# A change to a kernel

A Trainium2 kernel in raw Bass. Each change is traced through the code before it is run; then its result is given, and at the end why.

## The inputs

From the reference program:

~~~python
D_MODEL = 1024
BATCH = 1
SEQ = 256
DEPTH = 2
GRID_W = 64
CTX_LEN = 256
EPS = 1e-6
N_MOD = 6
DN_QK_HEADS = 8
DN_V_HEADS = 16
DN_HEAD_DIM = 128
DN_REP = DN_V_HEADS // DN_QK_HEADS
DN_KEY_W = DN_QK_HEADS * DN_HEAD_DIM
DN_VAL_W = DN_V_HEADS * DN_HEAD_DIM
DN_CONV_W = 2 * DN_KEY_W + DN_VAL_W
DN_IN_W = DN_CONV_W + DN_VAL_W + 4 * DN_V_HEADS
DN_CONV = 5
DN_CHUNK = 64
ATT_Q_HEADS = 8
ATT_KV_HEADS = 2
ATT_GROUP = ATT_Q_HEADS // ATT_KV_HEADS
ATT_HEAD_DIM = 128
ATT_Q_W = ATT_Q_HEADS * ATT_HEAD_DIM
ATT_KV_W = ATT_KV_HEADS * ATT_HEAD_DIM
ATT_IN_W = ATT_Q_W + 2 * ATT_KV_W
ATT_BLOCK = 128
ROPE_THETA = 10000.0
PEER_HEADS = 8
PEER_N_KEYS = 128
PEER_N_EXPERTS = PEER_N_KEYS * PEER_N_KEYS
PEER_QUERY_DIM = 256
PEER_HALF = PEER_QUERY_DIM // 2
PEER_TOPK = 16
PEER_TOKEN_BLOCK = 128
N_DN_LAYERS = (DEPTH + 1) // 2
N_ATT_LAYERS = DEPTH // 2
N_EVEN = (DEPTH + 1) // 2
N_ODD = DEPTH // 2
A_GROUPS = 4
A_CHUNK = 128
A_WIDTH = D_MODEL // 2
B_HEADS = 8
D_FF = 2816
def setup_inputs(seed=0):
    out = dict(first_inputs(seed))
    for name, value in second_inputs(seed + 1).items():
        if name != "x":
            out[name + "_2"] = value
    return out
def setup_inputs(seed=0):
    import zlib
    import numpy as np
    out = dict(_drawn_inputs(seed))
    spreads = {}
    factors = {'norm1_g': 5.161,
     'norm2_g': 4.017,
     'dn_norm_g': 6.973,
     'att_qn_g': 8.0,
     'att_kn_g': 8.0,
     'ev_q_norm_2': 8.0,
     'ev_k_norm_2': 8.0,
     'ev_v_norm_2': 3.838,
     'od_a_re_2': 64.0,
     'od_a_im_2': 18.418,
     'od_log_dt_2': 20.508,
     'od_b_re_2': 31.416,
     'od_b_im_2': 30.04,
     'od_c_re_2': 31.424,
     'od_c_im_2': 31.088,
     'ffn_conv_b_2': 3.439}
    for name, (base, spread) in spreads.items():
        noise = np.random.default_rng([zlib.crc32(name.encode()), seed]).standard_normal(out[name].shape)
        drawn = base * np.exp(spread * noise) if base else spread * noise
        out[name] = jnp.asarray(drawn.astype(out[name].dtype))
    for name, factor in factors.items():
        out[name] = (out[name] * factor).astype(out[name].dtype)
    return out
~~~

## The kernel

This version passes the check below. Parts that the changes do not touch are left out, as marked.

~~~python
import itertools
from contextlib import ExitStack
import numpy as np
import concourse.bass as bass
import concourse.mybir as mybir
F32 = mybir.dt.float32
BF16 = mybir.dt.bfloat16
U32 = mybir.dt.uint32
ALU = mybir.AluOpType
ACT = mybir.ActivationFunctionType
AX = mybir.AxisListType.X
MUL, ADD, SUB = ALU.mult, ALU.add, ALU.subtract
# ... lines 13 to 36 left out
    off, at = {}, 0
# ... lines 38 to 46 left out
    def up(self, name=None):
        self.n += self.step
        if name is not None:
            self.values[name] = self.n
        return self.sem, self.step
    def now(self):
        return self.sem, self.n
    def at(self, name):
        return self.sem, self.values[name] if self.total else 1
# ... lines 56 to 64 left out
        self.bufs, self.landed = bufs, landed
# ... lines 66 to 89 left out
        self.banks = [psum[:, b, :] for b in range(8)]
# ... lines 91 to 98 left out
        self.arena = self.tensor("arena", self.arena_n)
# ... lines 100 to 105 left out
    def lane(self, name):
        return self.count(name, 16)
# ... lines 108 to 118 left out
    def al3(self, a, b, c):
        return self.al(a * b * c).rearrange("p (a b c) -> p a b c", a=a, b=b)
# ... lines 121 to 129 left out
class Stage:
    def __init__(self, k, name):
        self.k, self.name = k, name
        self.P, self.V, self.S, self.G = (k.count(f"{n}_{name}") for n in ("pe", "dve", "act", "pool"))
        self.before = k.stages[-1] if k.stages else None
# ... lines 135 to 155 left out
    def sp(self, e):
        pass
    def turn(self, e, out, in_):
        n = in_.shape[0]
        return e.transpose(out, in_, self.k.const("ident")[0:n, 0:n])
def load_block(k, e, key, W, k0, nk, n0, nw):
    src = W[k0 * 128:(k0 + nk) * 128, n0:n0 + nw].rearrange("(k p) n -> p k n", p=128)
    k.ring.load(e, key, lambda a: a[:, 0:nk * nw].rearrange("p (k n) -> p k n", k=nk), src)
class TokenProj:
    def __init__(self, st, name, hT, KC, W, N, ntile, done, banks=None, base=0):
        self.st, self.name, self.hT, self.KC, self.W, self.N = st, name, hT, KC, W, N
        self.ntile, self.done, self.base = ntile, done, base
        self.banks = list(range(8)) if banks is None else banks
    def cols(self):
        return [(n0, min(512, self.N - n0)) for n0 in range(0, self.N, 512)]
    def rows(self):
        return [(k0, min(4, self.KC - k0)) for k0 in range(0, self.KC, 4)]
    def bank(self, t, n0):
# ... lines 174 to 183 stand in the diff
            for k0, nk in self.rows():
                key = (self.st.name, self.name, n0, k0)
# ... lines 186 to 201 left out
class FeatureProj:
    def __init__(self, st, name, hT, KC, W, N, nt, done, banks, base=0):
        self.st, self.name, self.hT, self.KC, self.W, self.N = st, name, hT, KC, W, N
        self.nt, self.done, self.banks, self.base = nt, done, banks, base
# ... lines 206 to 209 left out
    def sp(self, e):
        for n0 in range(0, self.N, 256):
            load_block(self.st.k, e, (self.st.name, self.name, n0), self.W, 0, self.KC, self.base + n0, 256)
    def pe(self, e, between=None):
        ring, P, nb = self.st.k.ring, self.st.P, len(self.banks)
        for n0 in range(0, self.N, 256):
# ... lines 216 to 233 left out
        self.st, self.tiles, self.hT, self.A, self.B = st, tiles, hT, A, B
# ... lines 235 to 245 left out
        st, S = self.st, self.st.S
# ... lines 247 to 256 left out
        st, S = self.st, self.st.S
# ... lines 258 to 268 left out
        st, V = self.st, self.st.V
# ... lines 270 to 284 left out
        st, V = self.st, self.st.V
# ... lines 286 to 300 left out
        st = self.st
# ... lines 302 to 306 left out
        st = self.st
# ... lines 308 to 319 left out
    def __init__(self, st, name, pieces, banks=(0, 1, 2, 3)):
        self.st, self.name, self.banks = st, name, banks
        self.groups = []
        for src, dst, marks in pieces:
# ... lines 324 to 335 left out
        for g, (src, dst, m, marks) in enumerate(self.groups):
# ... lines 337 to 344 left out
        src, dst, m, marks = self.groups[g]
# ... lines 346 to 360 left out
        self.rows = k.al(128)
# ... lines 362 to 369 left out
    def sp(self, e):
        i = self.k.i
        for n, (name, l) in enumerate(VECS):
            src = i[name] if l is None else i[name][l]
            e.dma_start(self.rows[8 * n:8 * n + 8, :], src.rearrange("(k p) -> k p", p=128)).then_inc(*self.lv.up())
        e.dma_start(self.rows[88:89, :], i["dn_norm_g"]).then_inc(*self.lv.up())
        e.dma_start(self.rows[89:93, :], i["ev_b_spatial_2"][0]).then_inc(*self.lv.up("v"))
# ... lines 377 to 384 left out
    for k0 in (0, 4):
        src = k.i["ada_w"][l][k0 * 128:(k0 + 4) * 128, n * 512:(n + 1) * 512].rearrange("(k p) n -> p k n", p=128)
        ring.load(e, (key, l, n, k0), lambda a: a.rearrange("p (k n) -> p k n", k=4), src)
def pe_ada_rows(st, e, ring, key, l, n, bank, mark):
    for k0 in (0, 4):
# ... lines 390 to 400 left out
        k.gates = [k.lane(f"gates{l}_stored") for l in range(2)]
# ... lines 402 to 404 left out
        self.rows, self.bias, self.bcol = k.al(2048), k.al(128), k.al(16)
        self.lb = k.lane("ada_bias_landed")
    def sp(self, e):
        for n in range(4):
            ada_rows(self.k, e, self.ring, "ada", 0, n)
# ... lines 410 to 419 left out
        k, P, V = self.k, self.P, self.V
# ... lines 421 to 439 left out
        k, V = self.k, self.V
# ... lines 441 to 455 left out
class DeltaNet(Stage):
    def __init__(self, k):
        super().__init__(k, "dn")
        self.W = k.i["dn_w_in"][0]
        self.hT = k.al2(8, 512)
        self.qT, self.kT, self.kt = k.al2(4, 512), k.al2(4, 512), k.al3(4, 4, 128)
        self.vt = k.al3(4, 8, 128)
        self.O = k.al3(4, 8, 128)
        nl = len(LEVELS)
        self.lev = k.al(2 * nl * 16).bitcast(BF16).rearrange("p (d l m) -> p d l m", d=2, l=nl)
        self.cw = k.al2(32, 5)
        self.al_, self.be, self.g = (k.al3(4, 2, 16) for _ in range(3))
# ... lines 468 to 479 stand in the diff
        self.arows = [k.al(512) for _ in range(4)]
        self.gsum, self.crow, self.id64 = self.arows[3], self.tmp[:, 0:128], k.al(64)
        k.top = work + 6688
# ... lines 483 to 485 left out
        k.top = work
        self.bufs = {(hg, d): [k.al3(1, 4, 128)[:, 0] for _ in range(8)] for hg in range(2) for d in range(2)}
# ... lines 488 to 493 stand in the diff
                           for n, a in ((3, 0), (3, 128), (3, 256), (5, 0))] for ch, b in self.bufs.items()}
        self.blocks = {ch: b[0].rearrange("p h m -> p (h m)").rearrange("p (l h m) -> p l h m", l=4, h=4)
                       for ch, b in self.bufs.items()}
# ... lines 497 to 500 left out
        self.st = k.al2(4, 8)
# ... lines 502 to 505 left out
        self.z = [TokenProj(self, f"z{h}", self.hT, 8, self.W, 1024, 4,
                            lambda t, n0, h=h: self.S.at(("z", h, t, n0)), base=4096 + h * 1024) for h in range(2)]
        self.l_lev, self.l_cw, self.l_alog = k.lane("lev_landed"), k.lane("dnconv_landed"), k.lane("alog_landed")
# ... lines 509 to 514 stand in the diff
        return self.k.banks[j % 3 if j < 12 else j % 4]
    def jobs(self, half):
        return [("q", half * 4 + n, n) for n in range(4)] + [("k", 8 + half * 4 + n, n) for n in range(4)] + \
               [("v", 16 + half * 8 + n, n) for n in range(8)]
    def sp(self, e):
        for k0 in (0, 4):
            load_block(self.k, e, ("dn", "gates", k0), self.W, k0, 4, 6144, 64)
        for half in range(2):
            jobs = self.jobs(half)
            for j in range(0, 16, 2):
                load_block(self.k, e, ("dn", "in", half, j), self.W, 0, 8, jobs[j][1] * 128, 256)
                if half == 0 and j == 0:
# ... lines 527 to 539 stand in the diff
    def pool_bias(self, e, half, m):
        for j, (l, n) in enumerate(self.LATE[half][4 * m:4 * m + 4]):
            e.dma_start(self.gb[m % 2][32 * j:32 * j + 2, :], self.k.i["ada_b"][l][512 * n:512 * n + 512].partition_broadcast(2),
                        ).then_inc(*self.l_gb[m % 2].up(("b", half, m)))
    def pool_store(self, e, half, m):
        e.wait_ge(*self.V.at(("fin", half, m)))
        for j, (l, n) in enumerate(self.LATE[half][4 * m:4 * m + 4]):
            e.dma_start(self.k.vecs_d[l, n // 2][:, n % 2 * 512:n % 2 * 512 + 512], self.gb[m % 2][32 * j:32 * j + 2, :],
                        ).then_inc(*self.k.gates[l].up(("m", m)))
        self.k.gates[half].mark("all")
    def pool_late(self, e, half):
        k, G = self.k, self.G
# ... lines 552 to 574 left out
        k, i, G = self.k, self.k.i, self.G
# ... lines 576 to 586 left out
        for half in range(2):
# ... lines 588 to 597 left out
    def pe(self, e):
        k, P, ring = self.k, self.P, self.k.ring
# ... lines 600 to 608 left out
        for k0 in (0, 4):
            e.wait_ge(*ring.ready(("dn", "gates", k0)))
            ws.append(ring.buf(("dn", "gates", k0))[:, 0:256].rearrange("p (k n) -> p k n", k=4) if ring.slot else None)
        for q in range(4):
            for a in range(2):
                m = e.matmul(k.banks[4][64 * a:64 * a + 64, :], ws[a][:, q, :], self.hT[:, 4 * a + q, :], start=q == 0, stop=q == 3,
                             tile_position=(0, 64 * a))
        m.then_inc(*P.up("gp"))
        for k0 in (0, 4):
            ring.free(("dn", "gates", k0), P)
        for half in range(2):
            if half:
                self.meet(e, P, "half")
            for j, (kind, c, n) in enumerate(self.jobs(half)):
# ... lines 623 to 627 left out
                elif j >= 3:
                    e.wait_ge(*self.S.at(("evac", half, j - 3)))
# ... lines 630 to 639 left out
                    self.pe_rows(e, half, j - 1)
                if j < len(self.LATE[half]):
# ... lines 642 to 656 stand in the diff
            for _ in z:
                pass
# ... lines 659 to 700 left out
    def pe_mod(self, e, half, j):
        b = self.k.banks[3]
        if j and j % 4 == 0 and j <= len(self.LATE[half]):
            e.wait_ge(*self.V.at(("arow", half, j - 1)))
            for q in range(4):
                m = e.matmul(b[32 * q:32 * q + 32, :], self.k.const("sel32"), self.arows[q], start=True, stop=True,
                             tile_position=(0, 32 * q))
            m.then_inc(*self.P.up(("fin", half, j // 4 - 1)))
        if half and j == 0:
            e.wait_ge(*self.l_crow.at("c0"))
            self.turn(e, b[:, 0:32], self.crow[0:32, :]).then_inc(*self.P.up("cols0"))
        if half and j == 13:
            e.wait_ge(*self.l_crow.at("c1"))
            e.wait_ge(*self.V.at(("fin", 1, 2)))
            self.turn(e, b[:, 0:64], self.crow[0:64, :]).then_inc(*self.P.up("cols1"))
    def pe_rows(self, e, half, j):
# ... lines 717 to 722 stand in the diff
            e.wait_ge(*self.S.at(("rows", half, j - 4)))
        kind, c, n = self.jobs(half)[j]
        src = self.qT[:, n, :] if kind == "q" else self.cvs[j % 2]
        for t in range(4):
            m = self.turn(e, self.k.banks[4 + j % 4][:, t * 128:(t + 1) * 128], src[:, t * 128:(t + 1) * 128])
        m.then_inc(*self.P.up(("rw", half, j)))
    def pe_keys(self, e, half, n):
        e.wait_ge(*self.V.at(("kts", half)))
        e.wait_ge(*self.S.at(("rows", half, 8 + n)))
# ... lines 732 to 743 left out
    def act(self, e):
        k, S = self.k, self.S
# ... lines 746 to 750 left out
        e.activation(self.sp_, self.g, ACT.Abs, bias=0.0, scale=1.0).then_inc(*S.up())
        e.wait_ge(*S.now())
        e.activation(self.sp_, self.sp_, ACT.Exp, bias=0.0, scale=-1.0).then_inc(*S.up("sp1"))
        e.wait_ge(*self.V.at("sp2"))
        e.activation(self.sp_, self.sp_, ACT.Ln, bias=0.0, scale=1.0).then_inc(*S.up("sp3"))
# ... lines 756 to 758 left out
        for half in range(2):
# ... lines 760 to 762 left out
            for j, (kind, c, n) in enumerate(jobs):
# ... lines 764 to 770 left out
                if j in (13, 15):
                    e.wait_ge(*self.P.at(("kT", half, j - 12)))
                    e.activation(self.kT[:, j - 12, :], k.banks[j - 8], ACT.Copy, bias=0.0, scale=1.0).then_inc(*S.up(("kTe", half, j - 12)))
                if half == 0 and j == 8:
                    e.wait_ge(*self.P.at("sums"))
                    bv = k.banks[6][:, 0:384].rearrange("p (n d w h) -> p n d w h", n=4, d=2, w=3)
# ... lines 777 to 782 stand in the diff
                             bias=0.0, scale=1.0).then_inc(*S.up(("evac", half, j)))
# ... lines 784 to 793 stand in the diff
            e.activation(self.st, self.st, ACT.Sqrt, bias=0.0, scale=1.0).then_inc(*S.up(("osd", half)))
            for n0 in (0, 512):
# ... lines 796 to 803 left out
            for t in range(4):
                e.wait_ge(*self.P.at(("oT", half, t, 4)))
                e.activation(self.oT[:, 4:8, t * 128:(t + 1) * 128], k.banks[t * 2 + 1].rearrange("p (h n) -> p h n", h=4),
                             ACT.Copy, bias=0.0, scale=k.vc[:, 88:89]).then_inc(*S.up(("oT", half)))
    def act_rows(self, e, half, j):
        S = self.S
        kind, c, n = self.jobs(half)[j]
# ... lines 811 to 823 left out
    def dve(self, e):
        k, V = self.k, self.V
# ... lines 826 to 846 left out
        for half in range(2):
# ... lines 848 to 851 left out
            for j, (kind, c, n) in enumerate(self.jobs(half)):
                if half == 0 and j == 8:
# ... lines 854 to 859 stand in the diff
                acc = self.cvs[j % 2].rearrange("p (s t) -> p s t", s=2)
                e.wait_ge(*self.S.at(("evac", half, j)))
                if j >= 2:
                    e.wait_ge(*self.P.at(("rw", half, j - 2)))
# ... lines 864 to 873 left out
            O = self.O
# ... lines 875 to 909 left out
    def place(self, half, ch, i):
        hg, d = ch
        n = ((0, 1, 2, 3) if d == 0 else (1, 0, 3, 2))[i]
        return n, slice(n * 128, (n + 1) * 128), half * 8 + hg * 4
    def near(self):
        out = []
        for other in range(2):
            for b in range(4):
                c = b ^ other
                out.append((slice(32 * b, 32 * b + 32), slice(32 * c, 32 * c + 32), slice(32 * other, 32 * other + 32)))
        for a in range(2):
            out.append((slice(64 * a, 64 * a + 64), slice(64 - 64 * a, 128 - 64 * a), slice(64, 128)))
        return out
# ... lines 923 to 929 left out
    def quarters(self):
        return [slice(32 * b, 32 * b + 32) for b in range(4)]
    def masks(self, d):
        return [self.k.const(n) for n in (("le", "gt") if d == 0 else ("ge", "lt"))]
# ... lines 934 to 955 stand in the diff
        for n in range(4 * self.PHASES + self.LAG):
            if n < 4 * self.PHASES:
# ... lines 958 to 962 left out
    def pe_z_first(self, e, half):
        ring, P, z = self.k.ring, self.P, self.z[half]
        e.wait_ge(*self.V.at((half, 3, self.chains[0], "S")))
        e.wait_ge(*self.V.at((half, 3, self.chains[1], "S")))
        for k0 in (0, 4):
# ... lines 968 to 979 left out
    def pe_chain(self, e, half, pair):
        P, V, S, G = self.P, self.V, self.S, self.G
        wide = lambda a: a.rearrange("p (h n) -> p h n", h=4)
# ... lines 983 to 998 stand in the diff
                    for q in range(2):
                        kq = self.kT[:, ch[0] * 2 + q, n * 128:(n + 1) * 128]
                        m = e.matmul(bv[rows, q, at], kq[:, rows], kq[:, cols], start=True, stop=True, tile_position=(0, rows.start))
                m.then_inc(*P.up(key("kk", ch)))
# ... lines 1003 to 1009 stand in the diff
                m.then_inc(*P.up(key("qk", ch)))
            yield
            for l in range(1, 5):
                for ch in pair:
                    Tc, Pc, Dc, Xc = self.small[ch]
                    X = wide(self.two(ch)[0][:, 256:384])
                    e.wait_ge(*G.at(key(f"lev{l}", ch)))
                    e.wait_ge(*V.at(key(f"P{l - 1}", ch)))
                    for h in range(4):
                        for r in self.quarters():
                            m = e.matmul(X[r, h, :], self.blocks[ch][r, l - 1, h, :], Pc[r, h, :], start=True, stop=True,
                                         tile_position=(r.start, r.start))
# ... lines 1022 to 1033 left out
            for ch in pair if not first else ():
                b1 = self.two(ch)[1]
                St, tok = self.bufs[ch][7].rearrange("p h n -> p (h n)"), self.place(half, ch, i)[1]
# ... lines 1037 to 1045 left out
            for h in range(4):
                for ch in pair:
                    D, Pc, X = self.bufs[ch][1], self.small[ch][1], wide(self.two(ch)[0][:, 256:384])
                    for src, dst in self.corners(5, ch[1]):
                        m = e.matmul(X[dst, h, :], D[src, h, 32:64], Pc[src, h, :], start=True, stop=True,
                                     tile_position=(src.start, dst.start))
# ... lines 1052 to 1100 left out
            for ch in pair:
                Pm, M1 = self.bufs[ch][4], self.bv[ch] if first else self.bufs[ch][6]
                b1 = self.two(ch)[1]
# ... lines 1104 to 1113 left out
            for ch in pair if not first else ():
                b0, tok = self.two(ch)[0], self.place(half, ch, i)[1]
# ... lines 1116 to 1121 left out
            for ch in pair:
                DT, T, b1 = self.bufs[ch][2], self.bufs[ch][3], self.two(ch)[1]
# ... lines 1124 to 1128 left out
            for ch in pair:
                D, T, b0 = self.bufs[ch][1], self.bufs[ch][3], self.two(ch)[0]
                e.wait_ge(*G.at(key("kr", ch)))
                e.wait_ge(*V.at(key("O", ch)))
# ... lines 1133 to 1136 left out
    def keys(self, ch):
        return self.bufs[ch][6].rearrange("p h n -> p (h n)")[:, 0:256].rearrange("p (q n) -> p q n", q=2)
# ... lines 1139 to 1166 stand in the diff
                    e.wait_ge(*P.at(key(f"X{l}", ch)))
                    e.activation(self.small[ch][3], wide(self.two(ch)[0][:, 256:384]), ACT.Copy, bias=0.0,
# ... lines 1169 to 1185 left out
            for ch in pair:
                (src, dst), = self.corners(6, ch[1])
                T, X = self.turned(ch)
                e.wait_ge(*P.at(key("X6", ch)))
                e.activation(T[dst], wide(self.two(ch)[0][:, 256:512])[dst], ACT.Copy, bias=0.0, scale=1.0).then_inc(*S.up())
                e.activation(X[dst], wide(self.two(ch)[0][:, 0:256])[dst], ACT.Copy, bias=0.0, scale=1.0).then_inc(*S.up(key("X6", ch)))
# ... lines 1192 to 1198 left out
            for ch in pair:
                e.wait_ge(*P.at(key("vn", ch)))
# ... lines 1201 to 1208 stand in the diff
        P, V, S, G = self.P, self.V, self.S, self.G
        rep = lambda a: a.unsqueeze(1).to_broadcast([128, 4, 128])
        four = lambda a: a.rearrange("p (h r) n -> p h r n", h=2)
        for i in range(4):
            first = i == 0
# ... lines 1214 to 1233 stand in the diff
                for a, b in ((1, 2), (2, 5)):
                    e.tensor_tensor(self.blocks[ch][:, a - 1:b - 1], Dc.unsqueeze(1).to_broadcast([128, b - a, 4, 32]),
                                    lev[:, a:b].unsqueeze(2).to_broadcast([128, b - a, 4, 32]), MUL).then_inc(*G.up(key(f"lev{a}", ch)))
# ... lines 1237 to 1240 left out
            for ch in pair:
                D, DT = self.bufs[ch][1], self.bufs[ch][2]
                e.tensor_tensor(D[:, :, 32:128], D[:, :, 32:128], beta(ch, 96), MUL).then_inc(*G.up(key("Db", ch)))
                e.wait_ge(*S.at(key("DT", ch)))
                e.tensor_tensor(DT, DT, rep(self.masks(ch[1])[0]), MUL).then_inc(*G.up(key("DTm", ch)))
# ... lines 1246 to 1267 left out
            for ch in pair:
                hg, d = ch
                n, tok, h0 = self.place(half, ch, i)
# ... lines 1271 to 1275 left out
            yield
            yield
# ... lines 1278 to 1287 stand in the diff
            m = j // 4 - 1
            e.wait_ge(*P.at(("fin", half, m)))
            e.wait_ge(*self.l_gb[m % 2].at(("b", half, m)))
            e.tensor_tensor(self.gb[m % 2], b, self.gb[m % 2], ADD).then_inc(*V.up(("fin", half, m)))
# ... lines 1292 to 1304 left out
    def dve_keys(self, e, half, j):
        V, S = self.V, self.S
        if j == 9:
            e.wait_ge(*S.at(("rows", half, 7)))
            for n, ss in enumerate((self.ssq, self.ssk)):
                e.tensor_scalar(ss, ss, 1e-06, None, ADD).then_inc(*V.up(("ssr", half, n)))
        elif j == 10:
# ... lines 1312 to 1316 left out
            for m in range(4):
                e.tensor_tensor(self.kt[:, m], self.kt[:, m], self.ssk[:, m, :].unsqueeze(2).to_broadcast([128, 4, 128]), MUL,
                                ).then_inc(*V.up(("kts", half)))
# ... lines 1320 to 1334 stand in the diff
    def dve_chain(self, e, half, pair):
        P, V, S, G = self.P, self.V, self.S, self.G
# ... lines 1337 to 1340 left out
        for i in range(4):
            first, fresh = i == 0, i in (0, 2)
            key = lambda name, ch: (half, i, ch, name)
# ... lines 1344 to 1353 stand in the diff
                D, kk = self.bufs[ch][1], self.keys(ch)
                n, tok, h0 = self.place(half, ch, i)
# ... lines 1356 to 1358 left out
                e.tensor_tensor(four(Dc), four(D[:, :, 0:32]), sm(kk[:, :, 0:32]), MUL).then_inc(*V.up())
                e.wait_ge(*V.now())
                e.tensor_tensor(Dc, Dc, self.be[:, n, ch[1], h0:h0 + 4].unsqueeze(2).to_broadcast([128, 4, 32]), MUL).then_inc(*V.up(key("Dc", ch)))
                e.wait_ge(*V.now())
                e.tensor_tensor(Tc, Dc, self.lev[:, ch[1], 0].unsqueeze(1).to_broadcast([128, 4, 32]), MUL).then_inc(*V.up())
                e.wait_ge(*V.now())
                e.tensor_tensor(Tc, self.k.const("id32").unsqueeze(1).to_broadcast([128, 4, 32]), Tc, SUB).then_inc(*V.up(key("T0", ch)))
# ... lines 1366 to 1369 left out
            for l in range(1, 5):
# ... lines 1371 to 1378 left out
                if l < 3:
                    D, kk = self.bufs[ch][1], self.keys(ch)
                    e.wait_ge(*G.at(key("Db", ch)))
                    e.tensor_tensor(four(D[:, :, 32:128]), four(D[:, :, 32:128]), sm(kk[:, :, 32:128]), MUL).then_inc(*V.up(key("Dk", ch)))
                else:
                    DT = self.bufs[ch][2]
# ... lines 1385 to 1396 left out
                    e.tensor_tensor(M1, self.bv[ch], M1, SUB).then_inc(*V.up(key("vb", ch)))
# ... lines 1398 to 1405 left out
            for ch in pair:
                gL = self.bufs[ch][0]
                b0, b1 = self.two(ch)
                n = self.place(half, ch, i)[0]
                Ov = self.O[:, n, ch[0] * 4:ch[0] * 4 + 4, :]
                if not first:
                    e.wait_ge(*P.at(key("qS", ch)))
                    e.tensor_tensor(gL, v4(b0), col(self.egc, ch), MUL).then_inc(*V.up())
                    e.wait_ge(*V.now())
                    if fresh:
                        e.wait_ge(*P.at(key("o", ch)))
                        e.tensor_tensor(Ov, gL, v4(b1), ADD).then_inc(*V.up(key("O", ch)))
                    else:
                        e.tensor_tensor(Ov, Ov, gL, ADD).then_inc(*V.up())
                        e.wait_ge(*P.at(key("o", ch)))
                        e.wait_ge(*V.now())
                        e.tensor_tensor(Ov, Ov, v4(b1), ADD).then_inc(*V.up(key("O", ch)))
# ... lines 1423 to 1431 stand in the diff
                b0 = self.two(ch)[0]
                e.wait_ge(*P.at(key("S", ch)))
                if first:
                    e.tensor_copy(St, v4(b0)).then_inc(*V.up(key("S", ch)))
                else:
                    e.tensor_tensor(St, St, col(self.egl, ch), MUL).then_inc(*V.up())
                    e.wait_ge(*V.now())
                    e.tensor_tensor(St, St, v4(b0), ADD).then_inc(*V.up(key("S", ch)))
# ... lines 1440 to 1442 left out
        self.st, self.tiles, self.hT, self.A, self.B = st, tiles, hT, A, B
        self.sq, self.xn, self.var = scr[0], scr[1:3], var
    def act_first(self, e):
        st, S = self.st, self.st.S
# ... lines 1447 to 1459 left out
        st, S = self.st, self.st.S
# ... lines 1461 to 1467 left out
        st, V = self.st, self.st.V
# ... lines 1469 to 1494 left out
        st, v = self.st, self.var[:, n:n + 2]
# ... lines 1496 to 1499 left out
        st = self.st
# ... lines 1501 to 1504 left out
        st = self.st
        e.wait_ge(*st.V.at(("n_x", n)))
        for half in range(2):
# ... lines 1508 to 1569 left out
    def sp(self, e):
        k, l = self.k, self.l
        k.ring.load(e, (self.name, "sk"), lambda a: a.rearrange("p (h d) -> p h d", h=16),
                    k.i["peer_sub_keys"][l].rearrange("h c k d -> k (h c) d"))
        for j in range(0, len(self.jobs), 2):
            load_block(k, e, self.query_key(j), k.i["peer_w_query"][l], 0, 8, self.jobs[j][0] * 128, 256)
        if self.nt > 2:
            self.ahead.sp(e, 0)
            e.wait_ge(*self.V.at(("x", 1)))
            e.dma_start(self.grow, k.vecs_d[l, 5, 1 if self.tiles[2] < 2 else 0].partition_broadcast(128)).then_inc(*self.l_late.up("g"))
            self.ahead.sp(e, 1)
    def pe(self, e):
        k, P, V, S = self.k, self.P, self.V, self.S
        self.enter(e)
        key = (self.name, "sk")
# ... lines 1585 to 1615 left out
        for kind in "qs":
# ... lines 1617 to 1619 left out
        k, P, V, S = self.k, self.P, self.V, self.S
# ... lines 1621 to 1625 left out
        if kind in ("q", "qa", "qb"):
# ... lines 1627 to 1655 left out
        for half in range(2):
# ... lines 1657 to 1660 left out
        k, P, V, S = self.k, self.P, self.V, self.S
# ... lines 1662 to 1679 left out
        k, P, V, S = self.k, self.P, self.V, self.S
# ... lines 1681 to 1719 left out
        for kind in "qs":
# ... lines 1721 to 1723 left out
        k, P, S = self.k, self.P, self.S
# ... lines 1725 to 1739 left out
        for half in range(2):
# ... lines 1741 to 1746 left out
        e.activation(b, b, ACT.Exp, bias=0.0, scale=1.0, accum_out=self.sm[u % 4]).then_inc(*self.S.up(("exp", u)))
# ... lines 1748 to 1767 left out
        k, P, V, S = self.k, self.P, self.V, self.S
# ... lines 1769 to 1804 left out
        V, g = self.V, 16 * u + s
# ... lines 1806 to 1813 left out
        V, S, c = self.V, self.S, slice(2 * q, 2 * q + 2)
# ... lines 1815 to 1824 left out
        k, V = self.k, self.V
# ... lines 1826 to 1835 left out
        V, wrk = self.V, self.wrk[:, 0:n]
# ... lines 1837 to 1849 left out
        P, V, S = self.P, self.V, self.S
# ... lines 1851 to 1901 left out
    e.activation(st, st, ACT.Sqrt, bias=0.0, scale=1.0).then_inc(*S.up((name, "sd")))
# ... lines 1903 to 1905 left out
        self.st, self.place, self.width, self.values, self.scale, self.put = st, place, width, values, scale, put
# ... lines 1907 to 1909 left out
        st, P, V, S = self.st, self.st.P, self.st.V, self.st.S
# ... lines 1911 to 1934 left out
        st, P, V, S = self.st, self.st.P, self.st.V, self.st.S
# ... lines 1936 to 1952 left out
        st, P, V, S = self.st, self.st.P, self.st.V, self.st.S
# ... lines 1954 to 1982 left out
        self.st, self.W = st, k.i["att_w_in"][0]
# ... lines 1984 to 2007 left out
    def sp(self, e, part):
        for n0, k0 in self.blocks()[3 * part:3 * part + 3]:
            load_block(self.st.k, e, ("ahead", n0, k0), self.W, k0, 4, n0, 512)
# ... lines 2011 to 2020 left out
        st, k = self.st, self.st.k
        P, V, S, ring = st.P, st.V, st.S, k.ring
# ... lines 2023 to 2032 left out
        for n0, k0 in self.blocks():
# ... lines 2034 to 2058 left out
        for half in range(2):
# ... lines 2060 to 2066 left out
        for k0 in (0, 4):
# ... lines 2068 to 2113 left out
        st, k = self.st, self.st.k
        P, V, S = st.P, st.V, st.S
# ... lines 2116 to 2122 left out
        e.activation(self.var, self.var, ACT.Sqrt, bias=0.0, scale=1.0).then_inc(*S.up("ax_sd"))
# ... lines 2124 to 2130 left out
        for n0 in (0, 512):
# ... lines 2132 to 2137 left out
        e.activation(self.sd, self.sd, ACT.Sqrt, bias=0.0, scale=1.0).then_inc(*S.up("ax_qsd"))
# ... lines 2139 to 2145 left out
        e.activation(self.varc, self.varc, ACT.Sqrt, bias=0.0, scale=1.0).then_inc(*S.up("ac_sd"))
# ... lines 2147 to 2166 left out
        e.activation(self.sdk, self.sdk, ACT.Sqrt, bias=0.0, scale=1.0).then_inc(*S.up("ax_ksd"))
# ... lines 2168 to 2195 left out
        S = self.st.S
# ... lines 2197 to 2341 left out
    def sp(self, e):
        self.op.sp(e)
# ... lines 2344 to 2567 left out
    def sp(self, e):
        self.proj.sp(e)
        self.out.sp(e)
# ... lines 2571 to 2940 left out
    def sp(self, e):
        self.up.sp(e)
        self.down.sp(e)
# ... lines 2944 to 3038 left out
    def sp(self, e):
        self.pp.sp(e)
        self.gp.sp(e)
# ... lines 3042 to 3083 left out
class S5(Stage):
    def __init__(self, k):
# ... lines 3086 to 3094 left out
        T = k.tables
# ... lines 3096 to 3102 left out
    def sp(self, e):
        self.glu.sp(e)
# ... lines 3105 to 3174 left out
    def pool(self, e):
        T, V, P, G = self.k.tables, self.V, self.P, self.G
# ... lines 3177 to 3183 left out
    def two(self, a):
        return a.unsqueeze(1).to_broadcast([128, 2, 256])
# ... lines 3186 to 3236 left out
    def sp(self, e):
        for c in (self.before.V,):
            if c.total:
                e.wait_ge(c.sem, c.total)
        e.dma_start(self.k.out[0].rearrange("(t p) d -> p t d", p=128), self.k.X[:, 2:4, :]).then_inc(*self.lane.up("out"))
        e.wait_ge(*self.lane.at("out"))
# ... lines 3243 to 3307 left out
~~~

## The check

Each version is built for the chip and then run in the instruction-level simulator with its race detector on. The run must end, and the outputs must be finite and agree with the reference within bounds. A version can fail by a data race, a semaphore race, a deadlock, NaN or inf, wrong values, a read of memory that it has not written, or a refusal by the build. The simulator fills memory that was never written with NaN and refuses most reads of bytes that still belong to an earlier tile. The race detector takes semaphore waits and drains, with what follows from them, as order. Queue order serves between TensorE's matmuls and transposes, except in the row-tile case below; on another engine it does not order a compute instruction's write after an earlier compute instruction's read, whatever the distance. It also counts as data races, when nothing orders them, two engines on one PSUM bank and 32-partition quadrant, reads included; two matmuls from different row tiles of one tiling mode into one bank and quadrant; and two Pool instructions in which different Q7 cores both read or both write the same 16 partitions, the cores being counted from each operand's start partition. A wait on an engine's compute instruction covers its earlier compute instructions. Most reads of SBUF or PSUM bytes last written under another tensor's name are refused, padding included.

## Change 1, to the kernel above

~~~diff
--- before.py
+++ after.py
@@ -174,10 +174,9 @@
         return self.st.k.banks[self.banks[(n0 // 512 * self.ntile + t) % len(self.banks)]]
     def mark(self, t, n0):
         return self.st.P.at((self.name, t, n0))
-    def sp(self, e):
-        for n0, nw in self.cols():
-            for k0, nk in self.rows():
-                load_block(self.st.k, e, (self.st.name, self.name, n0, k0), self.W, k0, nk, self.base + n0, nw)
+    def sp(self, e, a=0, b=None):
+        for (n0, nw), (k0, nk) in list(itertools.product(self.cols(), self.rows()))[a:b]:
+            load_block(self.st.k, e, (self.st.name, self.name, n0, k0), self.W, k0, nk, self.base + n0, nw)
     def pe(self, e, first=0):
         ring, P, nb = self.st.k.ring, self.st.P, len(self.banks)
         for n0, nw in self.cols()[first:]:
@@ -468,12 +467,16 @@
         self.egc, self.erl, self.egl, self.beg = (k.al3(4, 2, 16) for _ in range(4))
         self.gates = k.al3(4, 2, 32)
         self.ssq, self.ssk = k.al2(4, 4), k.al2(4, 4)
+        self.gcs, self.ngc = k.al3(4, 2, 16), k.al3(4, 2, 16)
+        self.gc_d = k.nc.dram_tensor("gc_d", [4, 2, 16, 128], F32, kind="Internal").ap()
+        self.gn_d = k.nc.dram_tensor("gn_d", [4, 2, 4, 16, 128], F32, kind="Internal").ap()
         work = k.top
         scr = k.al(3080)
         A, B = k.mod_cols(0, 0, range(4))
         self.norm = k.first_norm = Norm(self, range(4), self.hT, A, B, scr)
         self.tmp = k.al(2 * nl * 32)
         self.cr = k.al(5 * 128)
+        self.gcr = self.cr[:, 0:128]
         self.rows = k.al2(2, 32)
         self.sp_ = k.al3(4, 2, 16)
         self.r4 = [self.rows[:, n, :].rearrange("p (d h) -> p d h", d=2) for n in range(2)]
@@ -488,6 +491,8 @@
         self.pads = [k.al(520).rearrange("p (s t) -> p s t", s=2) for _ in range(2)]
         self.cvs = [k.al(512) for _ in range(2)]
         self.sqs = k.al(128)
+        self.rb = [[k.arena[:, work + 16384 + 1024 * d + 512 * n:work + 16896 + 1024 * d + 512 * n].rearrange("p (h m) -> p h m", h=4)
+                    for n in range(2)] for d in range(2)]
         self.chains = list(self.bufs)
         self.bv = {ch: k.al3(1, 4, 128)[:, 0] for ch in self.chains}
         self.small = {ch: [b[n].rearrange("p h m -> p (h m)")[:, a:a + 128].rearrange("p (h m) -> p h m", h=4)
@@ -509,6 +514,8 @@
         self.l_gs = k.lane("dn_gate_rows_landed")
         self.l_gb = [k.lane(f"late_ada_bias{n}_landed") for n in range(2)]
         self.l_crow = k.lane("mod_rows_landed")
+        self.l_gc = k.lane("decay_sums_stored")
+        self.l_rb = {ch: k.lane(f"decay_rows{ch[0]}{ch[1]}_landed") for ch in self.chains}
     LATE = [[(0, 4), (0, 5), (0, 6), (0, 7), (0, 8), (0, 9), (0, 10), (0, 11)],
             [(1, 0), (1, 1), (1, 2), (1, 3), (1, 6), (1, 7), (1, 8), (1, 9), (1, 4), (1, 5), (1, 10), (1, 11)]]
     def job_bank(self, j):
@@ -527,13 +534,47 @@
                     self.sp_late(e, 0, 0)
                 elif j > 2:
                     self.sp_late(e, half, j - 2)
-            self.z[half].sp(e)
+            if half == 0:
+                self.sp_sums(e)
+            e.wait_ge(*self.V.at(("fin", half, len(self.LATE[half]) // 4 - 1)))
+            for ch in self.chains:
+                self.sp_rows(e, half, 0, ch)
+            self.z[half].sp(e, 0, 3)
+            e.wait_ge(*self.P.at(("rw", half, 15)))
+            for i in range(1, 4):
+                for ch in self.chains:
+                    hg, d = ch
+                    if hg or i > 1:
+                        e.wait_ge(*self.S.at((half, i - 1 + hg, (1 - hg, d), "DT")))
+                        e.wait_ge(*self.S.at((half, i - 1 + hg, (1 - hg, d), "D")))
+                    self.sp_rows(e, half, i, ch)
+            self.z[half].sp(e, 3)
             if half == 0:
                 for c in (self.P, self.V, self.S, self.G):
                     e.wait_ge(*c.at(("chain", 0)))
                 self.sp_late(e, 1, 0)
             for k0 in range(0, 8, 2):
                 load_block(self.k, e, ("dn", "out", half, k0), self.k.i["dn_w_out"][0], half * 8 + k0, 2, 0, 1024)
+    def sp_sums(self, e):
+        e.wait_ge(*self.V.at("gcr"))
+        e.dma_start(self.gc_d.rearrange("n d h t -> (n d h) t"), self.gcr).then_inc(*self.l_gc.up())
+        for b in range(4):
+            for src, at, w in ((32 * b, 0, 32), (32 * (b ^ 1), 32, 32), (64 - 64 * (b // 2), 64, 64)):
+                for n in range(8):
+                    e.dma_start(self.gn_d[n // 2, n % 2, b][:, at:at + w], self.gcr[16 * n:16 * n + 16, src:src + w],
+                                ).then_inc(*self.l_gc.up("all"))
+        e.wait_ge(*self.l_gc.at("all"))
+    def sp_rows(self, e, half, i, ch):
+        n, tok, h0 = self.place(half, ch, i)
+        near, plain = self.decay_in(i, ch)
+        flat = lambda a: a.rearrange("p h m -> p (h m)")
+        lane = self.l_rb[ch]
+        e.dma_start(flat(plain), self.gc_d[n, ch[1], h0:h0 + 4].rearrange("h t -> (h t)").partition_broadcast(128)).then_inc(*lane.up())
+        for b, r in enumerate(self.quarters()):
+            e.dma_start(flat(near)[r], self.gn_d[n, ch[1], b, h0:h0 + 4].rearrange("h t -> (h t)").partition_broadcast(32),
+                        ).then_inc(*lane.up((half, i)))
+    def decay_in(self, i, ch):
+        return self.rb[ch[1]] if i else self.bufs[ch][1:3]
     def sp_late(self, e, half, j):
         for l, n in self.LATE[half][j:j + 2]:
             ada_rows(self.k, e, self.aring, "late", l, n)
@@ -642,15 +683,12 @@
                     self.pe_late(e, half, j)
                 if half == 0 and j == 8:
                     self.pe_sums(e)
+                if half == 0 and j == 9:
+                    e.wait_ge(*self.S.at("gcs"))
+                    self.turn(e, k.banks[6][:, 384:512], self.gcs.rearrange("p n d h -> p (n d h)")).then_inc(*P.up("gcr"))
                 if j >= 11 and j < 15:
                     self.pe_keys(e, half, j - 11)
-            for ch in self.chains[0:2]:
-                e.wait_ge(*self.S.at(("evac", half, 13 if ch == self.chains[0] else 15)))
-                self.pe_decay(e, half, 0, ch)
             self.pe_rows(e, half, 15)
-            for ch in self.chains[2:4]:
-                e.wait_ge(*self.S.at(("rows", half, 13 if ch == self.chains[2] else 15)))
-                self.pe_decay(e, half, 0, ch)
             z = self.pe_z_first(e, half)
             self.in_turns(self.pe_chain, e, half, z)
             P.mark(("chain", half))
@@ -717,6 +755,8 @@
         if half == 0 and j == 1:
             e.wait_ge(*self.V.at("gate"))
         e.wait_ge(*self.S.at(("silu", half, j)))
+        if half == 0 and j == 10:
+            e.wait_ge(*self.V.at("gcr"))
         if j >= 12:
             e.wait_ge(*(self.S if j % 2 else self.V).at(("kTe", half, j - 12)))
         elif j >= 4:
@@ -777,6 +817,9 @@
                     for t in range(4):
                         for w, dst in enumerate((self.egc, self.erl, self.egl)):
                             e.activation(dst[:, t], bv[:, t, :, w, :], ACT.Exp, bias=0.0, scale=1.0).then_inc(*S.up("sums"))
+                    for dst, sign in ((self.gcs, 1.0), (self.ngc, -1.0)):
+                        for t in range(4):
+                            e.activation(dst[:, t], bv[:, t, :, 0, :], ACT.Copy, bias=0.0, scale=sign).then_inc(*S.up("gcs"))
                 e.wait_ge(*self.P.at(("cv", half, j)))
                 e.wait_ge(*(self.V.at(("conv", half, j - 2)) if j >= 2 else self.V.at(("pads", half))))
                 e.activation(self.pads[j % 2][:, :, 2:258], self.job_bank(j).rearrange("p (s t) -> p s t", s=2), ACT.Copy,
@@ -784,10 +827,12 @@
                 e.wait_ge(*self.V.at(("conv", half, j)))
                 dst = self.qT[:, n, :] if kind == "q" else self.cvs[j % 2]
                 e.activation(dst, self.cvs[j % 2], ACT.Silu, bias=0.0, scale=1.0).then_inc(*S.up(("silu", half, j)))
-            self.act_decay(e, half, 0, self.chains[0])
+            e.wait_ge(*k.gates[half].at("all"))
             self.act_rows(e, half, 15)
-            for ch in self.chains[1:]:
-                self.act_decay(e, half, 0, ch)
+            for ch in self.chains:
+                self.act_near(e, half, 0, ch)
+                for name in ("D", "DT"):
+                    self.act_decay(e, half, 0, ch, name)
             self.in_turns(self.act_chain, e, half)
             self.meet(e, S, ("chain", half))
             e.wait_ge(*self.V.at(("om", half)))
@@ -854,6 +899,9 @@
                     e.wait_ge(*self.S.at("sums"))
                     e.wait_ge(*self.S.at("be"))
                     e.tensor_tensor(self.beg, self.be, self.egc, MUL).then_inc(*V.up("beg"))
+                if half == 0 and j == 10:
+                    e.wait_ge(*self.P.at("gcr"))
+                    e.tensor_copy(self.gcr, k.banks[6][:, 384:512]).then_inc(*V.up("gcr"))
                 self.dve_mod(e, half, j)
                 self.dve_keys(e, half, j)
                 p = self.pads[j % 2]
@@ -934,22 +982,7 @@
     def two(self, ch):
         b = 2 * (ch[0] * 2 + ch[1])
         return self.k.banks[b], self.k.banks[b + 1]
-    def pe_decay(self, e, half, i, ch, names=("DT", "D")):
-        gL, le = self.bufs[ch][0], self.masks(ch[1])[0]
-        b0, b1 = self.two(ch)
-        e.wait_ge(*self.V.at((half, i, ch, "gL")))
-        for name in names:
-            if i:
-                e.wait_ge(*self.V.at((half, i - 1, ch, "O" if name == "DT" else "S")))
-            if name == "DT":
-                for h in range(4):
-                    m = e.matmul(b1[:, h * 128:(h + 1) * 128], gL[:, h, :], le, start=True, stop=True)
-            else:
-                bv = b0.rearrange("p (h n) -> p h n", h=4)
-                for rows, cols, at in self.near():
-                    m = e.matmul(bv[rows, :, at], le[:, rows], gL[:, :, cols], start=True, stop=True, tile_position=(0, rows.start))
-            m.then_inc(*self.P.up((half, i, ch, name)))
-    PHASES, LAG = 28, 14
+    PHASES, LAG = 24, 12
     def in_turns(self, program, e, half, behind=()):
         first, second = (program(e, half, self.chains[a:a + 2]) for a in (0, 2))
         behind = iter(behind)
@@ -983,16 +1016,13 @@
         for i in range(4):
             first = i == 0
             key = lambda name, ch: (half, i, ch, name)
-            for name in ("DT", "D"):
-                for ch in pair:
-                    if not first:
-                        self.pe_decay(e, half, i, ch, (name,))
-                    yield
             for ch in pair:
                 n = self.place(half, ch, i)[0]
                 bv = self.two(ch)[0][:, 0:256].rearrange("p (q n) -> p q n", q=2)
-                e.wait_ge(*S.at(key("D", ch)))
+                if not first:
+                    e.wait_ge(*V.at((half, i - 1, ch, "S")))
                 if first:
+                    e.wait_ge(*S.at(("rows", half, 15)))
                     e.wait_ge(*S.at(("kTe", half, 3)))
                     e.wait_ge(*V.at(("kTe", half, 2)))
                 for rows, cols, at in self.near():
@@ -1003,7 +1033,8 @@
                 yield
             for ch in pair:
                 b1, tok = self.two(ch)[1], self.place(half, ch, i)[1]
-                e.wait_ge(*S.at(key("DT", ch)))
+                if not first:
+                    e.wait_ge(*V.at((half, i - 1, ch, "O")))
                 for q in range(2):
                     m = e.matmul(b1[:, q * 128:(q + 1) * 128], self.kT[:, ch[0] * 2 + q, tok], self.qT[:, ch[0] * 2 + q, tok],
                                  start=True, stop=True)
@@ -1139,28 +1170,36 @@
     def turned(self, ch):
         return [self.bufs[ch][n].rearrange("p h n -> p (h n)")[:, a:a + 256].rearrange("p (h n) -> p h n", h=4)
                 for n, a in ((3, 0), (5, 128))]
-    def act_decay(self, e, half, i, ch, names=("DT", "D")):
-        for name in names:
-            n = 1 if name == "DT" else 0
-            e.wait_ge(*self.P.at((half, i, ch, name)))
-            e.activation(self.bufs[ch][1 + n], self.two(ch)[n].rearrange("p (h n) -> p h n", h=4), ACT.Exp, bias=0.0,
-                         scale=1.0).then_inc(*self.S.up((half, i, ch, name)))
+    def act_near(self, e, half, i, ch):
+        n, tok, h0 = self.place(half, ch, i)
+        near, plain = self.decay_in(i, ch)
+        e.wait_ge(*self.l_rb[ch].at((half, i)))
+        for h in range(4):
+            a, c = h0 + h, ch[1]
+            e.activation(near[:, h, :], near[:, h, :], ACT.Relu, bias=self.ngc[:, n, c, a:a + 1], scale=1.0).then_inc(*self.S.up())
+            e.activation(plain[:, h, :], plain[:, h, :], ACT.Relu, bias=self.gcs[:, n, c, a:a + 1], scale=-1.0,
+                         ).then_inc(*self.S.up((half, i, ch, "x")))
+    def act_decay(self, e, half, i, ch, name):
+        n = 1 if name == "DT" else 0
+        if i:
+            e.wait_ge(*self.P.at((half, i - 1, ch, "o" if n else "S")))
+        e.wait_ge(*self.S.at((half, i, ch, "x")))
+        e.activation(self.bufs[ch][1 + n], self.decay_in(i, ch)[n], ACT.Exp, bias=0.0, scale=-1.0).then_inc(*self.S.up((half, i, ch, name)))
     def act_chain(self, e, half, pair):
         P, V, S, G = self.P, self.V, self.S, self.G
         wide = lambda a: a.rearrange("p (h n) -> p h n", h=4)
         for i in range(4):
             first = i == 0
             key = lambda name, ch: (half, i, ch, name)
-            for name in ("DT", "D"):
-                for ch in pair:
-                    if not first:
-                        self.act_decay(e, half, i, ch, (name,))
-                    yield
             for ch in pair:
+                if not first:
+                    self.act_decay(e, half, i, ch, "D")
                 e.wait_ge(*P.at(key("kk", ch)))
                 e.activation(self.keys(ch), self.two(ch)[0][:, 0:256].rearrange("p (q n) -> p q n", q=2), ACT.Copy, bias=0.0,
                              scale=1.0).then_inc(*S.up(key("kk", ch)))
                 yield
+            for ch in pair if not first else ():
+                self.act_decay(e, half, i, ch, "DT")
             yield
             for l in range(1, 5):
                 for ch in pair:
@@ -1201,8 +1240,10 @@
                 e.activation(self.bufs[ch][3], wide(self.two(ch)[1]), ACT.Copy, bias=0.0, scale=1.0).then_inc(*S.up(key("vn", ch)))
                 yield
             yield
-            yield
-            yield
+            for ch in pair:
+                if i < 3:
+                    self.act_near(e, half, i + 1, ch)
+                yield
             yield
             yield
     def pool_chain(self, e, half, pair):
@@ -1214,20 +1255,11 @@
             key = lambda name, ch: (half, i, ch, name)
             beta = lambda ch, w: self.be[:, self.place(half, ch, i)[0], ch[1], half * 8 + ch[0] * 4:half * 8 + ch[0] * 4 + 4].unsqueeze(
                 2).to_broadcast([128, 4, w])
-            for ch in pair:
-                n = self.place(half, ch, i)[0]
-                if first:
-                    e.wait_ge(*P.at(key("DT", ch)))
-                    e.wait_ge(*S.at(("rows", half, 15)))
-                    e.memset(self.bufs[ch][4], 0.0).then_inc(*G.up(key("zero", ch)))
-                elif i == 1:
-                    e.wait_ge(*P.at((half, 0, ch, "vn")))
-                else:
-                    e.wait_ge(*V.at((half, i - 1, ch, "vb")))
-                e.tensor_tensor(self.bv[ch], self.vt[:, n, ch[0] * 4:ch[0] * 4 + 4, :], beta(ch, 128), MUL).then_inc(*G.up(key("bv", ch)))
-                yield
-            yield
-            yield
+            for ch in pair if first else ():
+                e.wait_ge(*V.at(("fin", half, len(self.LATE[half]) // 4 - 1)))
+                e.wait_ge(*S.at(("rows", half, 15)))
+                e.memset(self.bufs[ch][4], 0.0).then_inc(*G.up(key("zero", ch)))
+                self.pool_values(e, half, 0, ch)
             for ch in pair:
                 Dc, lev = self.small[ch][2], self.lev[:, ch[1]]
                 e.wait_ge(*V.at(key("Dc", ch)))
@@ -1278,10 +1310,17 @@
             yield
             yield
             yield
-            yield
-            yield
-            yield
-            yield
+            for ch in pair:
+                if i < 3:
+                    e.wait_ge(*(V.at(key("vb", ch)) if i else P.at(key("vn", ch))))
+                    self.pool_values(e, half, i + 1, ch)
+                yield
+            yield
+            yield
+    def pool_values(self, e, half, i, ch):
+        n, tok, h0 = self.place(half, ch, i)
+        e.tensor_tensor(self.bv[ch], self.vt[:, n, ch[0] * 4:ch[0] * 4 + 4, :],
+                        self.be[:, n, ch[1], h0:h0 + 4].unsqueeze(2).to_broadcast([128, 4, 128]), MUL).then_inc(*self.G.up((half, i, ch, "bv")))
     def dve_mod(self, e, half, j):
         k, P, V, b = self.k, self.P, self.V, self.k.banks[3]
         if j and j % 4 == 0 and j <= len(self.LATE[half]):
@@ -1320,15 +1359,6 @@
         if j in (12, 14):
             e.wait_ge(*self.P.at(("kT", half, j - 12)))
             e.tensor_copy(self.kT[:, j - 12, :], self.k.banks[j - 8]).then_inc(*V.up(("kTe", half, j - 12)))
-        if j == 14:
-            e.wait_ge(*self.k.gates[half].at("all"))
-            for ch in self.chains:
-                self.dve_decay(e, half, 0, ch)
-    def dve_decay(self, e, half, i, ch):
-        n, tok, h0 = self.place(half, ch, i)
-        e.tensor_tensor(self.bufs[ch][0], self.masks(ch[1])[1].unsqueeze(1).to_broadcast([128, 4, 128]),
-                        self.g[:, n, ch[1], h0:h0 + 4].unsqueeze(2).to_broadcast([128, 4, 128]),
-                        MUL).then_inc(*self.V.up((half, i, ch, "gL")))
     def dve_turn(self, e, src, dst):
         a, b = (x.rearrange("p h n -> p (h n)") for x in (src, dst))
         return e.transpose(b, a)
@@ -1344,10 +1374,6 @@
             def col(a, ch):
                 n, tok, h0 = self.place(half, ch, i)
                 return a[:, n, ch[1], h0:h0 + 4].unsqueeze(2).to_broadcast([128, 4, 128])
-            yield
-            yield
-            yield
-            yield
             sm = lambda a: a.unsqueeze(2).to_broadcast([128, 2, 2, a.shape[2]])
             for ch in pair:
                 Tc, Pc, Dc, Xc = self.small[ch]
@@ -1423,9 +1449,6 @@
                 else:
                     e.wait_ge(*P.at(key("o", ch)))
                     e.tensor_copy(Ov, v4(b1)).then_inc(*V.up(key("O", ch)))
-                if i < 3:
-                    e.wait_ge(*V.now())
-                    self.dve_decay(e, half, i + 1, ch)
                 yield
             for ch in pair:
                 St = self.bufs[ch][7]
~~~

### Trace

1. Hunks in order.
   - `TokenProj.sp` takes a slice `a:b` of its (column, row) blocks.
   - `gcs`, `ngc`, DRAM `gc_d`, `gn_d`, and `gcr` as a view of `cr`.
   - `rb`, arena views at `work + 16384`.
   - Lanes `l_gc` and one `l_rb[ch]` per chain.
   - `DeltaNet.sp` gains `sp_sums`, `sp_rows` and a split of the z loads.
   - `pe`: a `gcr` transpose into bank 6 columns 384:512 at j=9; the first decays go.
   - `pe_rows`: a wait on V `gcr` at j=10.
   - `act`: writes `gcs`/`ngc`, waits `gates`, then runs `act_near` and `act_decay`.
   - `dve`: a copy into `gcr` at j=10.
   - `pe_decay` goes; `PHASES, LAG = 24, 12`.
   - `pe_chain`: waits change to V `S` and V `O`.
   - Act, Pool and DVE chains drop phases; `pool_values` is factored out; `dve_decay` goes.

2. Does the z slice cover all blocks? N=1024 and KC=8 give 2×2 = 4 blocks; `sp(e, 0, 3)` and `sp(e, 3)` cover 0..2 and 3, in the old order. `pe_z_first` begins after the first pair's i=3 `S`. The last `sp_rows` before block 3 needs only `(half, 3, (0, d), "D"/"DT")`, which comes earlier in that pair's work. No cycle shows here; the ring's slot count is left out.

3. Do the `rb` views hit live data? `bufs` takes 4×8×512 = 16384 columns from `work`. Then `pads` take 1040 and `cvs` 1024, so `rb` (16384..18432) overlays `pads` (16384..17424) and most of `cvs` (17424..18448). `sqs` starts at 18448 and is clear. The i≥1 rows follow `e.wait_ge(*self.P.at(("rw", half, 15)))`; the transpose of job 15 follows `silu` 15, which follows `conv` 15. The last readers of `pads` and `cvs` are covered. All are arena views, and half 1 refers to `("pads", half)`, so the padding has a producer per half.

4. Is one `rb` pair per direction safe for two chains? For (i=1, hg=1), SP waits S `(half, 1, (0,d), "DT")` and `"D"`. For (i=2, hg=0), it waits S `(half, 1, (1,d), ...)`. Both Exp reads of the former owner end before the overwrite. Act needs the (1,d) rows of i+1 at second-pair phase about 20, that is 12+20 = 32, whereas the first pair's next `D` is at 24 and `DT` about 26. The order is feasible and the overwrites are ordered.

5. Bank 6 in half 0: the sums occupy columns 0:384. PE waits S `gcs` before the transpose, so Act has read the sums. DVE copies at j=10 after P `gcr`; `pe_rows` 10 also goes to bank 6 (4+10%4) and now waits V `gcr`. Act's `gcs` needs `sums`, issued at PE job 8, before the PE wait at j=9. Closed. The transpose puts `n*32+d*16+h` on partitions, matching `gc_d`. The three `gn_d` pieces 32b, 32(b^1), 64-64(b//2) at 0, 32, 64 equal `near()`.

6. Is the mathematics the same? `near` becomes relu(G_col - G_row) and `plain` becomes relu(G_row - G_col); Exp with scale -1 gives the causal decay and 1 on the masked side, as the removed matmuls did. The `near` arrays feed `bufs[1]` (D) and `plain` feeds `bufs[2]` (DT), as `decay_in(i, ch)[n]` selects.

7. Removed waits. `kk` overwrote b0 after S `D`; it now waits V `S` of i-1, the last reader of b0, and on the first trip S `rows` 15 and both `kTe`. `qk` waits V `O` of i-1. Act writes D only after P `S` of i-1 and DT after P `o` of i-1, the last PE readers of those buffers. Yields: PE, Act and DVE each lose 4 per trip; Pool loses 4 at the head and replaces 4 by 4 at the tail. 28-4 = 24.

8. Are the i=0 rows safe in `bufs[ch][1:3]`? They wait V `fin` for the last m, which covers `arows` and the late ring's readers. The old code also waited `gates ... "all"`, meaning the `gb` stores had finished. SP does not. Act does, before `act_rows` 15, and Pool reaches its `memset` through S `rows` 15. Whether `gb` lies under `bufs[ch][1:3]` depends on allocations left out, so this stays open.

9. Semaphore values of `l_rb[(0,0)]` in half 0. One `sp_rows` issues five DMAs: `plain` and four `near` quarters, 5×16 = 80. The label for i=0 is 80, and for i=1 it is 160. Act waits ≥80 in `act_near(e, half, 0, ch)`. Can the second five add to the count before the first five have all landed?

10. SP order is: i=0 rows for four chains, `z.sp(e, 0, 3)`, the wait on P `rw` 15, then i=1. The further wait is under `if hg or i > 1:`, false for hg=0, i=1. So for chains (0,0) and (0,1) only `rw` 15 stands between the two groups.

11. Does `rw` 15 imply that Act saw 80? On Act the order is `silu` 15, the `gates` wait, `act_rows` 15, then `act_near`. PE's `pe_rows` 15 needs `silu` 15, S `kTe` 3 and an earlier reader of the bank, and none of these follows an `l_rb` wait. `rw` 15 is in fact what `act_rows` 15 consumes, so it precedes `act_near`. Ring loads wait on PE frees, not on `l_rb`. Nothing orders the landing of the first five ahead of the issue of the next five.

12. Does queue order close it? The Trainium skill's DMA page says completion is not FIFO per issuing engine, and that two DMAs in flight on one semaphore let a wait pass on the later one's early increments. Thus ≥80 can be met by increments from i=1 while a quarter of i=0 is still missing. In long practice the first rows have a head start of three weight loads, but a head start is not a wait.

13. The other groups: (i=1, hg=1) waits an Act `D` of i=1, which follows all four i=0 `act_near` calls. (i=2, hg=0) likewise follows the second pair's i=1 Exp. Half 1 follows the meet of all engines. `l_gc` has one wait, at its total of 97×16. Only the two hg=0 lanes are exposed, once per half.

14. Forecast: the geometry, banks and arithmetic hold. The unordered second group on `l_rb[(0,0)]` and `l_rb[(0,1)]` is present on every schedule and meets a detector that takes waits and drains, with what follows from them, as order. The possible `gb` overlap ranks below it, as its addresses are not printed. A semaphore race is expected.

Verdict before the run: it fails with a semaphore race (chance of passing: 22 in 100).

### Result

The version failed with a semaphore race.

~~~text
SemaphoreRace: Activation (I-26109) waits for semaphore $141 decay_rows00_landed >= 80, which can be met by SP (I-218) (incremented it to 16), SP (I-219) (incremented it to 32), SP (I-220) (incremented it to 48), SP (I-221) (incremented it to 64), SP (I-222) (incremented it to 80) and also by SP (I-219) (incremented it to 32), SP (I-220) (incremented it to 48), SP (I-221) (incremented it to 64), SP (I-222) (incremented it to 80), SP (I-245) (incremented it to 96): on hardware the wait may pass after either.
~~~

## Trying a fix

Steps 9 to 11 found this fault. I-218 to I-222 are the five i=0 DMAs on `decay_rows00_landed`; I-245 is the first i=1 DMA, whose 16 can replace I-218's. For `hg == 0, i == 1`, SP must wait for `act_near`'s "x", which follows Activation's >= 80 wait.

~~~diff
--- before.py
+++ after.py
@@ -548,4 +548,6 @@
                         e.wait_ge(*self.S.at((half, i - 1 + hg, (1 - hg, d), "DT")))
                         e.wait_ge(*self.S.at((half, i - 1 + hg, (1 - hg, d), "D")))
+                    else:
+                        e.wait_ge(*self.S.at((half, 0, ch, "x")))
                     self.sp_rows(e, half, i, ch)
             self.z[half].sp(e, 3)
~~~

The "x" mark follows the lane wait on Activation, so every i=1 increment for (0,0) and (0,1) is issued after that wait, in both halves. No cycle is expected: the i=0 rows are issued already, and `act_near` at i=0 needs nothing that SP issues later. The other groups are ordered as step 13 says. The main risk is a hidden data race, likely over `gb` under the first row buffers, whose address is left out. Chance of passing: 66 in 100.

The patched version passed the check.

The run confirms that the wait on "x" removes the race and that neither a deadlock nor the data race feared at `gb` appears; a chip was not tried. The patch cures the fault. It orders a little more than landing: SP also waits for Activation's Relu, so for `hg == 0` a chain's i=1 row loads come after that chain's own i=0 Relu. The `gb` risk was a guess at left-out lines.

## Why change 1 failed

The deciding rule is in the Trainium skill's DMA page: when two DMAs in flight share one semaphore, a wait can pass on the later one's early increments. An uncounted increment is safe when ordered after the wait, or after the increments that it counted. Before the change no lane carried decay rows: `pe_decay` summed the decays by matmul, marked on the PE count.

A chip could be harmed: Act might run Relu on rows not yet landed, and a late row could overwrite the result.

The trace in hindsight. The forecast was right, and by the real cause. Steps 9 to 12 decided it and hold. The message names the first of the two lanes in step 13. The totals 16384, 97 × 16 and 28 - 4 = 24 recount correctly. Steps 2, 4 and 8 lean on left-out ring slots, phases and `gb` addresses. The patched version keeps the lines that they judge and passes, so what these steps left open closes for the checker.

To carry over. When a change prefetches a later group of DMAs on a lane whose earlier group is still awaited, look for a wait that orders the later group's increments after the consumer's wait on the lane, or after all the increments of the earlier group that this wait counts, and check the first trip, where a conditional wait may be skipped.
